# A change to a kernel

A Trainium2 kernel in Tile for eight cores. Each change is traced through the code before it is run; then its result is given, and at the end why.

## The inputs

From the reference program:

~~~python
D_MODEL = 1024
BATCH = 1
SEQ = 512
DEPTH = 1
HEAD_DIM = 64
A_HEADS = 8
A_KV = 2
A_GROUP = A_HEADS // A_KV
A_WINDOW = 128
B_HEADS = 8
B_KV = 2
B_GROUP = B_HEADS // B_KV
CMP_LEN = 32
CMP_STRIDE = 16
CMP_HIDDEN = 256
SLC_LEN = 64
SLC_TOPK = 16
B_WINDOW = 512
Q_BLOCK = 128
REL_BUCKETS = 32
REL_MAX_EXACT = 16
REL_MAX_DIST = 128
PEER_HEADS = 8
PEER_KEYS = 128
PEER_EXPERTS = PEER_KEYS * PEER_KEYS
PEER_QDIM = 256
PEER_HALF = PEER_QDIM // 2
PEER_TOPK = 16
PEER_CHUNK = 128
PLE_DIM = 256
EPS = 1e-6
A_QW = A_HEADS * HEAD_DIM
A_KVW = A_KV * HEAD_DIM
B_QW = B_HEADS * HEAD_DIM
B_KVW = B_KV * HEAD_DIM
IN_SPLIT_SIZES = (A_QW, A_KVW, A_KVW, B_QW, B_KVW, B_KVW, B_KVW, B_KVW, B_KVW, B_KVW, 3 * B_HEADS, 2 * D_MODEL)
IN_COLS = sum(IN_SPLIT_SIZES)
kernel_name = "hybrid_swa_nsa_peer_block"
_drawn_inputs = setup_float32
def setup_float32(seed: int = 0) -> dict:
    key = jax.random.key(0)
    ks = jax.random.split(key, 32)
    f32 = jnp.float32
    def nrm(k, shape, scale):
        return jax.random.normal(k, shape, f32) * scale
    L, D = DEPTH, D_MODEL
    return {
        'x': nrm(ks[0], (BATCH, SEQ, D), 1.0),
        'p': nrm(ks[1], (DEPTH, BATCH, SEQ, PLE_DIM), 1.0),
        'g_mix': 1.0 + nrm(ks[2], (L, D), 0.05),
        'w_in': nrm(ks[3], (L, D, IN_COLS), D ** -0.5),
        'a_sink': nrm(ks[4], (L, A_KV, A_GROUP), 0.5),
        'rel_bias': nrm(ks[5], (REL_BUCKETS, A_HEADS + B_HEADS), 0.5),
        'cmp_pos': nrm(ks[6], (L, CMP_LEN, HEAD_DIM), 0.1),
        'cmp_k_w1': nrm(ks[7], (L, CMP_LEN * HEAD_DIM, CMP_HIDDEN), (CMP_LEN * HEAD_DIM) ** -0.5),
        'cmp_k_w2': nrm(ks[8], (L, CMP_HIDDEN, HEAD_DIM), CMP_HIDDEN ** -0.5),
        'cmp_v_w1': nrm(ks[9], (L, CMP_LEN * HEAD_DIM, CMP_HIDDEN), (CMP_LEN * HEAD_DIM) ** -0.5),
        'cmp_v_w2': nrm(ks[10], (L, CMP_HIDDEN, HEAD_DIM), CMP_HIDDEN ** -0.5),
        'w_up_a': nrm(ks[11], (L, A_QW, D), A_QW ** -0.5),
        'w_up_b': nrm(ks[12], (L, B_QW, D), B_QW ** -0.5),
        'w_o': nrm(ks[13], (L, D, D), D ** -0.5),
        'g_ffn': 1.0 + nrm(ks[14], (L, D), 0.05),
        'peer_wq': nrm(ks[15], (L, D, PEER_HEADS * PEER_QDIM), D ** -0.5),
        'peer_k1': nrm(ks[16], (L, PEER_KEYS, PEER_HALF), PEER_HALF ** -0.5),
        'peer_k2': nrm(ks[17], (L, PEER_KEYS, PEER_HALF), PEER_HALF ** -0.5),
        'peer_u': nrm(ks[18], (L, PEER_EXPERTS, D), D ** -0.5),
        'peer_v': nrm(ks[19], (L, PEER_EXPERTS, D), 0.5),
        'g_ple': 1.0 + nrm(ks[20], (L, D), 0.05),
        'w_ple_gate': nrm(ks[21], (L, D, D), D ** -0.5),
        'w_ple': nrm(ks[22], (L, PLE_DIM, D), PLE_DIM ** -0.5),
        'g_final': 1.0 + nrm(ks[23], (D,), 0.05),
    }
def setup_float32(seed=0):
    import zlib
    import numpy as np
    out = dict(_drawn_inputs(seed))
    spreads = {}
    factors = {'a_sink': 6.374, 'g_ple': 6.548}
    for name, (base, spread) in spreads.items():
        noise = np.random.default_rng([zlib.crc32(name.encode()), seed]).standard_normal(out[name].shape)
        drawn = base * np.exp(spread * noise) if base else spread * noise
        out[name] = __import__('jax').numpy.asarray(drawn.astype(out[name].dtype))
    for name, factor in factors.items():
        out[name] = (out[name] * factor).astype(out[name].dtype)
    return out
def setup_inputs():
    return {k: jnp.asarray(v).astype(jnp.bfloat16) for k, v in setup_float32(0).items()}
~~~

## The kernel

This version passes the check below. Parts that the changes do not touch are left out, as marked.

~~~python
import numpy as np
import ml_dtypes
import concourse.bass as bass
import concourse.tile as tile
from concourse import mybir
from concourse.kernels.custom_comms.mesh import tile_mesh_einops_device
F32 = mybir.dt.float32
BF = mybir.dt.bfloat16
FH = mybir.dt.float16
I32 = mybir.dt.int32
ACT = mybir.ActivationFunctionType
ALU = mybir.AluOpType
AX = mybir.AxisListType
CORES = ("core_a", "core_b", "hbm")
GROUPS = [list(range(8))]
NEG = -1.0e30
# ... lines 17 to 29 left out
def _bias_select():
    sel = np.zeros((33, 2, 384), np.float32)
    for m in range(384):
        d = 255 - m
        if d >= 0:
            b = _bucket_of(d)
            sel[b, 0, m] = 1.0
            if d < 128:
                sel[b, 1, m] = 1.0
            else:
                sel[32, 1, m] = NEG
        else:
            sel[32, 0, m] = NEG
            sel[32, 1, m] = NEG
    return sel.astype(ml_dtypes.bfloat16)
def kernel(tc, ins, outs):
    nc = tc.nc
    out = outs[0]
    pid = nc.partition_id()
    grp = nc.snap(pid // 4, min_val=0, max_val=1)
    x = ins["x"][0]
# ... lines 51 to 61 stand in the diff
        def tp_tile(shape, name, dt=BF):
# ... lines 63 to 78 stand in the diff
        wcol(192, grp * 64 + 1536, 64)
# ... lines 80 to 108 stand in the diff
        def preload(func):
            nc.scalar.activation(junk[:], eps[:], func)
        preload(ACT.Sqrt)
        ident = con.tile([128, 128], BF, name="ident")
# ... lines 113 to 157 stand in the diff
        xo = con.tile([64, 1024], BF, name="xo", tag="c_d")
# ... lines 159 to 192 stand in the diff
            nc.scalar.activation(rstd[:, n:n + 1], ssq[:, n:n + 1], ACT.Sqrt, bias=eps[:], scale=1.0 / 1024)
# ... lines 194 to 204 stand in the diff
            for c in range(8):
                nc.tensor.matmul(pz[:], lhsT=wz[:, c, c0:c0 + m], rhs=hT[:, c, :], start=(c == 0), stop=(c == 7))
            return pz
        qT = con.tile([128, 512], FH, name="qT", tag="c_a")
        kT = con.tile([128, 512], FH, name="kT", tag="c_e")
        kwT = con.tile([128, 512], FH, name="kwT", tag="c_f")
        pz = proj(0, 128)
# ... lines 212 to 217 stand in the diff
                v = src.rearrange("d (b l2) -> d b l2", l2=2)[:, :, l2]
                for lh in range(2):
                    vv = v[:, lh * 8:lh * 8 + 31 * 8].rearrange("d (b l) -> d l b", l=8)
                    nc.vector.tensor_tensor(
                        out=cin[l2 * 64:(l2 + 1) * 64, j, lh * 8:(lh + 1) * 8, :], in0=vv,
                        in1=posT[:, lh * 8:(lh + 1) * 8, l2:l2 + 1].to_broadcast((64, 8, 31)), op=ALU.add)
        pz = proj(256, 128)
        nc.scalar.copy(kwT[64:128, :], pz[64:128, :])
# ... lines 226 to 228 left out
        vnat = con.tile([128, 4, 192], FH, name="vnat", tag="c_i")
        eg = con.tile([128, 4, 3], F32, name="eg")
        osn = con.tile([128, 8, 64], FH, name="osn")
        PTc = con.tile([31, 4, 128], FH, name="PTc")
        vc = con.tile([31, 64], FH, name="vc")
        kcT = con.tile([128, 31], FH, name="kcT")
# ... lines 235 to 239 left out
        def scores(i):
            nk, k0, na = geo(i)
            qs = slice(i * 128, (i + 1) * 128)
            mx = wk.tile([128, 3], F32, name=f"mx{i}", tag="mx")
            den = wk.tile([128, 3], F32, name=f"den{i}", tag="den")
            P = Pt[i] = wk.tile([128, 1288], FH, name=f"P{i}", tag="P")
            st_[i] = den
            jobs = (
                (0, 0, nk, bB[:, 512 - nk:512], qT[64:128, qs], kT[64:128, 0:nk], nk),
                (1, nk, nk, bB[:, 512 - nk:512], qT[64:128, qs], kwT[64:128, 0:nk], nk),
                (2, 2 * nk, na + 1, bA[:, 256 - na:257], qT[0:64, qs], kT[0:64, k0:nk], na),
            )
            for b, o, w, bias, q_, k_, kn in jobs:
                s_ = mm_tile([128, w], f"s{i}_{b}")
                nc.tensor.matmul(s_[:], lhsT=ident[:], rhs=bias, start=True, stop=False, skip_group_check=True)
                nc.tensor.matmul(s_[:, 0:kn], lhsT=q_, rhs=k_, start=False, stop=True, skip_group_check=True)
                nc.vector.tensor_reduce(mx[:, b:b + 1], s_[:], axis=AX.X, op=ALU.max, negate=True)
                nc.scalar.activation(P[:, o:o + w], s_[:], ACT.Exp, bias=mx[:, b:b + 1], accum_out=den[:, b:b + 1])
        def scale_p(i):
            nk, k0, na = geo(i)
            den, P = st_[i], Pt[i]
            nc.vector.tensor_mul(den[:, 0:2], den[:, 0:2], eg[:, i, 1:3])
            nc.vector.reciprocal(den[:], den[:])
            for b, o, w in ((0, 0, nk), (1, nk, nk), (2, 2 * nk, na)):
                nc.vector.tensor_scalar_mul(P[:, o:o + w], P[:, o:o + w], den[:, b:b + 1])
        def trans(i):
            nk, k0, na = geo(i)
            nb = (2 * nk + na) // 128
            P = Pt[i]
            PT = PTt[i] = wk.tile([128, 10, 128], FH, name=f"PT{i}", tag="PT")
            for b0 in range(0, nb, 8):
                n_ = min(8, nb - b0)
                pt = tp_tile([128, n_, 128], f"pt{i}_{b0}", FH)
                for b in range(n_):
                    nc.tensor.transpose(pt[:, b, :], P[:, (b0 + b) * 128:(b0 + b + 1) * 128], idh[:])
                h_ = max(n_ // 2, 1)
                nc.vector.tensor_copy(PT[:, b0:b0 + h_, :], pt[:, 0:h_, :])
                if n_ > h_:
                    nc.scalar.copy(PT[:, b0 + h_:b0 + n_, :], pt[:, h_:n_, :])
        def pv_(i):
            nk, k0, na = geo(i)
            PT, n = PTt[i], i + 1
            ops = sm_tile([128, 128], f"ops{i}")
            for kb in range(n):
                nc.tensor.matmul(ops[64:128, :], lhsT=vnat[:, kb, 64:128], rhs=PT[:, kb, :], start=(kb == 0), stop=False)
                nc.tensor.matmul(ops[64:128, :], lhsT=vnat[:, kb, 128:192], rhs=PT[:, n + kb, :], start=False, stop=False)
            nc.tensor.matmul(ops[64:128, :], lhsT=vc[:], rhs=PTc[:, i, :], start=False, stop=True)
            for kb in range(na // 128):
                nc.tensor.matmul(ops[0:64, :], lhsT=vnat[:, k0 // 128 + kb, 0:64], rhs=PT[:, 2 * n + kb, :],
                                 start=(kb == 0), stop=(kb == na // 128 - 1))
# ... lines 290 to 296 stand in the diff
            nc.scalar.copy(vnat[:, n, :], pv[:, 0:192])
            nc.scalar.activation(eg[:, n, :], pv[:, 192:216].rearrange("p (j h) -> p j h", h=8)[:, :, bass.ds(pid, 1)],
# ... lines 299 to 310 stand in the diff
        nc.vector.tensor_mul(h2_[:], hv[:], hv[:])
# ... lines 312 to 322 stand in the diff
        nc.scalar.mul(kcT[64:128, :], kcps[64:128, :], 0.5)
        vcps = sm_tile([31, 64], "vcps")
# ... lines 325 to 332 stand in the diff
                             stop=(i == 3), skip_group_check=True)
        mxc = con.tile([128, 4], F32, name="mxc")
        dnc = con.tile([128, 4], F32, name="dnc")
        pcf = con.tile([128, 4, 32], F32, name="pcf")
        pch = con.tile([128, 4, 32], FH, name="pch")
# ... lines 338 to 386 stand in the diff
        kkT = con.tile([128, 2, 128], BF, name="kkT")
        nc.vector.tensor_copy(kkT[:], kkps[:])
        pps = tp_tile([128, 2, 64], "pps")
        for j in range(2):
# ... lines 391 to 398 stand in the diff
            ya = mm_tile([128, 4, 64], f"ya{h}")
            yb = sm_tile([128, 4, 64], f"yb{h}")
# ... lines 401 to 407 stand in the diff
                    nc.tensor.matmul(yb[:, c, :], lhsT=wup[64:128, r, cc], rhs=orc[64:128, r, :], start=(r == 0), stop=(r == 7))
            mixa = wk.tile([128, 4, 64], F32, name="mixa", tag="k2", bufs=4)
            mixb = wk.tile([128, 4, 64], F32, name="mixb", tag="k2", bufs=4)
# ... lines 411 to 416 stand in the diff
            for k in range(8):
                nc.tensor.matmul(x2p[:, c, :], lhsT=wo[:, k, c * 128:(c + 1) * 128], rhs=mix[:, k, :],
                                 start=False, stop=(k == 7))
        def b3(ap2):
            return ap2.unsqueeze(1).to_broadcast((128, 8, 64))
        def gb(g, n=8):
            return g.unsqueeze(2).to_broadcast((128, n, 64))
        x2T = con.tile([128, 8, 64], F32, name="x2T")
        h2T = con.tile([128, 8, 64], FH, name="h2T")
        sq = wk.tile([128, 8, 64], BF, name="sq", tag="k2", bufs=4)
# ... lines 427 to 432 stand in the diff
        rs = wk.tile([128, 64], F32, name="rs")
        nc.scalar.activation(rs[:], st[:], ACT.Sqrt, bias=eps[:], scale=1.0 / 1024)
        nc.vector.reciprocal(rs[:], rs[:])
# ... lines 436 to 454 stand in the diff
                    g4 = 2 * q4 + g2
                    nc.tensor.matmul(sps[:, f, g2, :], lhsT=pq[:, f, 2 * g4:2 * g4 + 2, :].rearrange("p a t -> p (a t)"),
                                     rhs=kkT[:, f, :], start=True, stop=True)
            sp = wk.tile([128, 4, 128], F32, name=f"sp{q4}", tag="k2", bufs=4)
            nc.vector.scalar_tensor_tensor(out=sp[:].bitcast(I32), in0=sps[:].rearrange("p f g n -> p (f g) n").bitcast(I32), scalar=-128,
                                           in1=iota_i[:].unsqueeze(1).to_broadcast((128, 4, 128)),
                                           op0=ALU.bitwise_and, op1=ALU.bitwise_or)
            sp2 = wk.tile([128, 4, 128], F32, name=f"sp2{q4}", tag="k2", bufs=4)
            vs = [V[:, f, 2 * q4 + g2, :] for f in range(2) for g2 in range(2)]
            for n in range(4):
                nc.vector.max(out=vs[n][:, 0:8], in_=sp[:, n, :])
            for n in range(4):
# ... lines 467 to 481 stand in the diff
        cand = con.tile([128, 4, 54], F32, name="cand", tag="c_g")
        pay = con.tile([128, 4, 54], I32, name="pay", tag="c_h0")
        o = 0
        for a0, a1, nb in ((0, 1, 16), (1, 2, 8), (2, 4, 5), (4, 8, 3), (8, 16, 1)):
            na = a1 - a0
            shp = (128, 4, na, nb)
            for dst, src, op in ((cand, V, ALU.add), (pay, Ix, ALU.bitwise_or)):
                nc.vector.tensor_tensor(
                    out=dst[:, :, o:o + na * nb].rearrange("p g (a b) -> p g a b", b=nb),
                    in0=src[:, 0, :, a0:a1].unsqueeze(3).to_broadcast(shp),
                    in1=src[:, 1, :, 0:nb].unsqueeze(2).to_broadcast(shp), op=op)
            o += na * nb
        SC = con.tile([128, 4, 16], F32, name="SC")
        SP = con.tile([128, 4, 16], F32, name="SP")
        def top16(dst, src, nm):
            c2 = wk.tile([128, 4, 54], F32, name=f"c2{nm}", tag="c2", bufs=1)
            for g4 in range(4):
                nc.vector.max(out=dst[:, g4, 0:8], in_=src[:, g4, :])
            for g4 in range(4):
                nc.vector.match_replace(out=c2[:, g4, :], in_to_replace=dst[:, g4, 0:8], in_values=src[:, g4, :], imm_value=-3.0e38)
# ... lines 502 to 511 left out
        candi = cand[:].bitcast(I32)
        nc.vector.scalar_tensor_tensor(out=candi, in0=candi, scalar=-16384, in1=pay[:], op0=ALU.bitwise_and, op1=ALU.bitwise_or)
        top16(SP, cand, "b")
        SPi = SP[:].bitcast(I32)
        i1i = con.tile([128, 4, 16], I32, name="i1i")
        i2i = con.tile([128, 4, 16], I32, name="i2i")
# ... lines 518 to 522 left out
        Xm = con.tile([128, 3, 2, 64], FH, name="Xm", tag="c_h1")
        nc.gpsimd.memset(Xm[:], 0.0)
        for hp in range(2):
            pr = slice(hp * 64, hp * 64 + 64)
            v4 = lambda q: Xm[pr, q, hp, :].rearrange("p (g k) -> p g k", g=4)
# ... lines 528 to 533 stand in the diff
        T3 = con.tile([128, 3, 64], FH, name="T3", tag="c_i")
        nc.vector.tensor_copy(T3[:], tps[:])
        ohm = big.tile([128, 2, 2, 128, 16], FH, name="ohm", tag="t16d")
# ... lines 537 to 542 stand in the diff
            nc.vector.tensor_tensor(out=oh[:, 0], in0=iota_r[:], in1=tb(0), op=ALU.is_equal)
            nc.vector.tensor_tensor(out=oh[:, 0], in0=oh[:, 0], in1=tb(2), op=ALU.mult)
            nc.vector.tensor_tensor(out=oh[:, 1], in0=iota_r[:], in1=tb(1), op=ALU.is_equal)
            for t4 in range(4):
                gp = sm_tile([128, 4, 128], f"gp{q}_{t4}")
                for tt in range(4):
                    t = t4 * 4 + tt
# ... lines 550 to 574 stand in the diff
        snds = big.tile([128, 4, 8, 2, 64], FH, name="snds", tag="t16b")
        rcvs = big.tile([128, 4, 8, 2, 64], FH, name="rcvs", tag="t8a")
        sgp = tp_tile([128, 8, 64], "sgp", F32)
        st3 = tp_tile([128, 64], "st3", F32)
# ... lines 579 to 590 stand in the diff
                    nc.scalar.copy(snds[:, h, :, d, :], op_[:].rearrange("p (s t) -> p s t", s=8))
            tile_mesh_einops_device(tc, rcvs[:, h].rearrange("p r d t -> p r (d t)"), snds[:, h].rearrange("p s d t -> p s (d t)"),
                                    rearrange="R P S F -> S P R F", replica_groups=GROUPS)
        def sum_piece(h):
            sp_ = sm_tile([128, 2, 64], f"xs{h}")
            for r in range(8):
                nc.tensor.matmul(sp_[:], lhsT=idh[:], rhs=rcvs[:, h, r], start=(r == 0), stop=(r == 7))
            ks = slice(2 * h, 2 * h + 2)
            nc.vector.tensor_add(x3T[:, ks, :], sp_[:], x2T[:, ks, :])
            nc.vector.tensor_tensor(out=g3[:, ks, :], in0=x3T[:, ks, :], in1=gb(gple[:, ks], 2), op=ALU.mult)
            nc.scalar.activation(sq3[:, ks, :], x3T[:, ks, :], ACT.Square)
            for k in (2 * h, 2 * h + 1):
                nc.tensor.matmul(st3[:], lhsT=ones[:], rhs=sq3[:, k, :], start=(k == 0), stop=(k == 7), skip_group_check=True)
            for k in (2 * h, 2 * h + 1):
                for c in range(8):
# ... lines 606 to 611 stand in the diff
        sum_piece(3)
        rs3 = wk.tile([128, 64], F32, name="rs3", tag="rs")
# ... lines 614 to 616 left out
        sg = wk.tile([128, 8, 64], F32, name="sg", tag="k2", bufs=4)
        nc.vector.tensor_tensor(out=sg[:], in0=sgp[:], in1=b3(rs3[:]), op=ALU.mult)
        nc.scalar.activation(sg[:], sg[:], ACT.Tanh, scale=0.5)
        preload(ACT.Sqrt)
        x4T = wk.tile([128, 8, 64], F32, name="x4T", tag="k2", bufs=4)
        nc.vector.scalar_tensor_tensor(out=sg[:], in0=sg[:], scalar=1.0, in1=pwT[:], op0=ALU.add, op1=ALU.mult)
        nc.vector.tensor_add(x4T[:], sg[:], x3T[:])
        sq4 = wk.tile([128, 8, 64], BF, name="sq4", tag="k2", bufs=4)
        nc.scalar.activation(sq4[:], x4T[:], ACT.Square)
        yT = wk.tile([128, 8, 64], F32, name="yT", tag="k2", bufs=4)
        nc.vector.tensor_tensor(out=yT[:], in0=x4T[:], in1=gb(gfin), op=ALU.mult)
        st4 = sm_tile([64, 1], "st4")
        for c in range(8):
            nc.tensor.matmul(st4[:], lhsT=sq4[:, c, :], rhs=ones[:, 0:1], start=(c == 0), stop=(c == 7))
        rs4 = wk.tile([64, 1], F32, name="rs4")
# ... lines 632 to 645 stand in the diff
~~~

## The check

Each version is built for the chip and then run in the instruction-level simulator with its race detector on. The run must end, and the outputs must be finite and agree with the reference within bounds. A version can fail by a data race, a semaphore race, a deadlock, NaN or inf, wrong values, a read of memory that it has not written, or a refusal by the build. The simulator fills memory that was never written with NaN and refuses most reads of bytes that still belong to an earlier tile. Tile gives a tile its slot at its first write; tiles of one tag take their slots in the order in which the code first writes them, while other ready work may be reordered; a deadlock over slots is found when the kernel is built.

## Change 1, to the kernel above

~~~diff
--- before.py
+++ after.py
@@ -51,11 +51,14 @@
     w_in = ins["w_in"][0]
     def kp(ap, p=128):
         return ap.rearrange("(c p) n -> p c n", p=p)
+    E = mybir.EngineType
+    SYNC = mybir.DependencyInfo(mybir.DependencyClass.Sync, mybir.DependencyReason.DATA)
     with (
         tc.sbuf_pool(name="big", bufs=1) as big,
         tc.sbuf_pool(name="con", bufs=1) as con,
         tc.sbuf_pool(name="wk", bufs=2) as wk,
         tc.psum_pool(name="ps", bufs=1) as ps,
+        tc.manual_schedule(engines={E.PE, E.Activation, E.DVE, E.SP}),
     ):
         def mm_tile(shape, name):
             return ps.tile(shape, F32, name=name, tag="mm", bufs=3)
@@ -63,16 +66,33 @@
             return ps.tile(shape, dt, name=name, tag="tp", bufs=3)
         def sm_tile(shape, name):
             return ps.tile(shape, F32, name=name, tag="sm", bufs=2)
+        def after(ins, dep):
+            tc.add_manual_dep(ins.ins, dep.ins.name, SYNC, reason="keep the DMA queue short")
+        bulk = []
+        def ld(out_, in_, gate=None, depth=None):
+            ins = nc.sync.dma_start(out=out_, in_=in_)
+            if depth is not None and len(bulk) >= depth:
+                after(ins, bulk[-depth])
+            if gate is not None:
+                after(ins, gate)
+            bulk.append(ins)
+            return ins
+        rel = con.tile([32, 16], BF, name="rel")
+        nc.scalar.dma_start(out=rel[:], in_=ins["rel_bias"][:, :])
+        sel_d = nc.inline_tensor(_bias_select(), name="bias_select")
+        sel = con.tile([33, 2, 384], BF, name="sel", tag="c_g")
+        nc.scalar.dma_start(out=sel[:], in_=sel_d[:])
+        grow = con.tile([32, 128], BF, name="grow")
+        nc.scalar.dma_start(out=grow[0:8, :], in_=ins["g_mix"][0].rearrange("(c p) -> c p", p=128))
+        for j, nm in ((1, "g_ffn"), (2, "g_ple")):
+            nc.gpsimd.dma_start(out=grow[8 * j:8 * j + 8, :], in_=ins[nm][0].rearrange("(c p) -> c p", p=128))
+        nc.gpsimd.dma_start(out=grow[24:32, :], in_=ins["g_final"][:].rearrange("(c p) -> c p", p=128))
         x_sb = big.tile([128, 4, 1024], BF, name="x_sb", tag="t8a")
         for n in range(4):
-            nc.sync.dma_start(out=x_sb[:, n, :], in_=x[n * 128:(n + 1) * 128, :])
-        grow = con.tile([32, 128], BF, name="grow")
-        for j, nm in enumerate(("g_mix", "g_ffn", "g_ple")):
-            nc.gpsimd.dma_start(out=grow[8 * j:8 * j + 8, :], in_=ins[nm][0].rearrange("(c p) -> c p", p=128))
-        nc.gpsimd.dma_start(out=grow[24:32, :], in_=ins["g_final"][:].rearrange("(c p) -> c p", p=128))
+            ld(x_sb[:, n, :], x[n * 128:(n + 1) * 128, :])
         wz = big.tile([128, 8, 920], BF, name="wz", tag="t16d")
         def wcol(dst, src, n):
-            nc.sync.dma_start(out=wz[:, :, dst:dst + n], in_=kp(w_in[:, bass.ds(src, n)]))
+            ld(wz[:, :, dst:dst + n], kp(w_in[:, bass.ds(src, n)]))
         wcol(0, pid * 64, 64)
         wcol(64, pid * 64 + 768, 64)
         wcol(128, grp * 64 + 512, 64)
@@ -80,29 +100,55 @@
         wcol(256, grp * 64 + 1280, 64)
         wcol(320, grp * 64 + 1792, 64)
         wcol(384, grp * 64 + 1408, 64)
-        w1 = big.tile([128, 2, 16, 256], BF, name="w1", tag="t16a")
-        nc.sync.dma_start(out=w1[:, 0], in_=kp(ins["cmp_k_w1"][0]))
         wcol(448, grp * 64 + 640, 64)
         wcol(512, grp * 64 + 1664, 64)
         wcol(576, grp * 64 + 1920, 64)
-        nc.sync.dma_start(out=wz[:, :, 640:664], in_=kp(w_in[:, 2048:2072]))
-        nc.sync.dma_start(out=w1[:, 1], in_=kp(ins["cmp_v_w1"][0]))
+        ld(wz[:, :, 640:664], kp(w_in[:, 2048:2072]))
+        w1 = big.tile([128, 2, 16, 256], BF, name="w1", tag="t16a")
+        for j, nm in enumerate(("cmp_k_w1", "cmp_v_w1")):
+            for c in range(4):
+                ld(w1[:, j, 4 * c:4 * c + 4], kp(ins[nm][0][c * 512:(c + 1) * 512]), depth=4)
         w2 = con.tile([128, 2, 2, 64], BF, name="w2")
-        nc.sync.dma_start(out=w2[:, 0], in_=kp(ins["cmp_k_w2"][0]))
-        nc.sync.dma_start(out=w2[:, 1], in_=kp(ins["cmp_v_w2"][0]))
-        wcol(664, pid * 128 + 2072, 128)
-        wcol(792, pid * 128 + 3096, 128)
-        tabs = con.tile([33, 2], BF, name="tabs")
-        nc.vector.memset(tabs[32:33, :], 1.0)
-        nc.gpsimd.dma_start(out=tabs[0:32, 0:1], in_=ins["rel_bias"][:, bass.ds(pid, 1)])
-        nc.gpsimd.dma_start(out=tabs[0:32, 1:2], in_=ins["rel_bias"][:, bass.ds(pid + 8, 1)])
-        sel_d = nc.inline_tensor(_bias_select(), name="bias_select")
-        sel = con.tile([33, 2, 384], BF, name="sel", tag="c_g")
-        nc.gpsimd.dma_start(out=sel[:], in_=sel_d[:])
-        pos_sb = con.tile([32, 64], BF, name="pos_sb")
-        nc.gpsimd.dma_start(out=pos_sb[:], in_=ins["cmp_pos"][0])
-        sink1 = con.tile([128, 1], BF, name="sink1")
-        nc.gpsimd.dma_start(out=sink1[:], in_=ins["a_sink"][0].to_broadcast((128, 1)))
+        ld(w2[:, 0], kp(ins["cmp_k_w2"][0]))
+        ld(w2[:, 1], kp(ins["cmp_v_w2"][0]))
+        u_d = ins["peer_u"][0]
+        uT = big.tile([128, 16, 8, 128], BF, name="uT")
+        us = {}
+        def load_u(e, gate=None):
+            if e in (0, 1, 2, 3, 8, 9, 10, 11):
+                us[e] = wk.tile([128, 1024], BF, name=f"us{e}", tag="us", bufs=4)[:]
+            elif e == 4:
+                t = big.tile([128, 4, 1024], BF, name="us4", tag="t8a")
+                for k in range(4):
+                    us[4 + k] = t[:, k]
+            elif e == 12:
+                t = big.tile([128, 4, 1024], BF, name="us12", tag="t8b")
+                for k in range(4):
+                    us[12 + k] = t[:, k]
+            ld(us[e], u_d[e * 128:(e + 1) * 128, :], depth=3, gate=gate)
+        def tr_u(e, eng):
+            ups = tp_tile([128, 8, 128], f"ups{e}")
+            for c in range(8):
+                nc.tensor.transpose(ups[:, c, :], us[e][:, c * 128:(c + 1) * 128], ident[:])
+            if eng == "a":
+                nc.scalar.copy(uT[:, e], ups[:])
+            else:
+                nc.vector.tensor_copy(uT[:, e], ups[:])
+        for e in range(4):
+            load_u(e)
+        wup = big.tile([128, 8, 1024], BF, name="wup", tag="t16b")
+        for j, nm in enumerate(("w_up_a", "w_up_b")):
+            for c in range(4):
+                ld(wup[64 * j:64 * j + 64, 2 * c:2 * c + 2], kp(ins[nm][0][c * 128:(c + 1) * 128], 64), depth=3)
+        wo = big.tile([128, 8, 1024], BF, name="wo", tag="t16c")
+        for c in range(0, 8, 2):
+            ld(wo[:, c:c + 2], kp(ins["w_o"][0][c * 128:(c + 2) * 128]), depth=2)
+        for c in range(2):
+            for j in range(2):
+                ld(wz[:, 4 * c:4 * c + 4, 664 + 128 * j:792 + 128 * j],
+                   kp(w_in[c * 512:(c + 1) * 512, bass.ds(pid * 128 + 2072 + 1024 * j, 128)]), depth=3)
+        for e in range(4, 8):
+            load_u(e)
         eps = con.tile([128, 1], F32, name="eps")
         nc.vector.memset(eps[:], EPS)
         junk = con.tile([128, 1], F32, name="junk")
@@ -113,45 +159,45 @@
         nc.vector.memset(ident[:], 1.0)
         nc.gpsimd.affine_select(out=ident[:], in_=ident[:], pattern=[[-1, 128]], compare_op=ALU.is_equal,
                                 fill=0.0, base=0, channel_multiplier=1)
+        ones = con.tile([128, 128], BF, name="ones")
+        nc.vector.memset(ones[:], 1.0)
+        cmask = con.tile([128, 4, 32], BF, name="cmask")
+        nc.vector.memset(cmask[:], 0.0)
+        nc.gpsimd.affine_select(out=cmask[:], in_=cmask[:], pattern=[[128, 4], [-16, 32]], compare_op=ALU.is_ge,
+                                fill=NEG, base=-31, channel_multiplier=1)
+        nc.gpsimd.memset(cmask[:, :, 31:32], -1.0e29)
+        iota_i = con.tile([128, 128], I32, name="iota_i")
+        nc.gpsimd.iota(iota_i[:], pattern=[[1, 128]], base=0, channel_multiplier=0)
         idh = con.tile([128, 128], FH, name="idh")
         nc.vector.tensor_copy(idh[:], ident[:])
         idf = con.tile([128, 128], F32, name="idf")
         nc.vector.tensor_copy(idf[:], ident[:])
         id2 = con.tile([128, 64], FH, name="id2")
         nc.vector.tensor_add(id2[:], ident[:, 0:64], ident[:, 64:128])
-        ones = con.tile([128, 128], BF, name="ones")
-        nc.vector.memset(ones[:], 1.0)
-        iota_i = con.tile([128, 128], I32, name="iota_i")
-        nc.gpsimd.iota(iota_i[:], pattern=[[1, 128]], base=0, channel_multiplier=0)
-        cmask = con.tile([128, 4, 32], BF, name="cmask")
-        nc.vector.memset(cmask[:], 0.0)
-        nc.gpsimd.affine_select(out=cmask[:], in_=cmask[:], pattern=[[128, 4], [-16, 32]], compare_op=ALU.is_ge,
-                                fill=NEG, base=-31, channel_multiplier=1)
-        nc.gpsimd.memset(cmask[:, :, 31:32], -1.0e29)
-        gps = tp_tile([128, 32], "gps")
-        nc.tensor.transpose(gps[:], grow[:], ident[0:32, 0:32])
-        gT = con.tile([128, 32], F32, name="gT")
-        nc.vector.tensor_copy(gT[:], gps[:])
-        gmix, gffn, gple, gfin = (gT[:, 8 * j:8 * j + 8] for j in range(4))
+        pos_sb = con.tile([32, 64], BF, name="pos_sb")
+        nc.gpsimd.dma_start(out=pos_sb[:], in_=ins["cmp_pos"][0])
+        sink1 = con.tile([128, 1], BF, name="sink1")
+        nc.gpsimd.dma_start(out=sink1[:], in_=ins["a_sink"][0].to_broadcast((128, 1)))
         tabb = con.tile([33, 2, 128], BF, name="tabb")
-        for j in range(2):
-            nc.vector.tensor_copy(tabb[:, j, :], tabs[:, j:j + 1].to_broadcast((33, 128)))
+        nc.vector.memset(tabb[32:33], 1.0)
+        nc.vector.tensor_copy(tabb[0:32, 0, :], rel[:, bass.ds(pid, 1)].to_broadcast((32, 128)))
+        nc.vector.tensor_copy(tabb[0:32, 1, :], rel[:, bass.ds(pid + 8, 1)].to_broadcast((32, 128)))
         bA = con.tile([128, 257], BF, name="bA")
         bB = con.tile([128, 512], BF, name="bB")
-        for j in range(2):
+        erow = []
+        for j in (1, 0):
             eps_ps = sm_tile([128, 384], f"eps_ps{j}")
             nc.tensor.matmul(eps_ps[:], lhsT=tabb[:, j, :], rhs=sel[:, 1 - j, :], start=True, stop=True)
-            erow = con.tile([128, 384], BF, name=f"erow{j}", tag=f"c_h{j}")
-            nc.vector.tensor_copy(erow[:], eps_ps[:])
+            er = con.tile([128, 384], BF, name=f"erow{j}", tag=f"c_h{j}")
+            nc.vector.tensor_copy(er[:], eps_ps[:])
             scr = nc.dram_tensor(f"bias_scr{j}", [128, 384], BF, kind="Internal")
-            nc.gpsimd.dma_start(out=scr[:], in_=erow[:])
+            nc.gpsimd.dma_start(out=scr[:], in_=er[:])
             skew = bass.AP(tensor=scr, offset=127, ap=[[383, 128], [1, 256]])
             if j == 0:
                 nc.gpsimd.dma_start(out=bA[:, 0:256], in_=skew)
-                nc.vector.tensor_copy(bA[:, 256:257], sink1[:])
             else:
                 nc.gpsimd.dma_start(out=bB[:, 256:512], in_=skew)
-                nc.vector.tensor_copy(bB[:, 0:256], erow[:, 0:1].to_broadcast((128, 256)))
+                nc.vector.tensor_copy(bB[:, 0:256], er[:, 0:1].to_broadcast((128, 256)))
         kk = con.tile([128, 2, 128], BF, name="kk")
         nc.gpsimd.dma_start(out=kk[:, 0], in_=ins["peer_k1"][0])
         nc.gpsimd.dma_start(out=kk[:, 1], in_=ins["peer_k2"][0])
@@ -159,34 +205,17 @@
         nc.gpsimd.dma_start(out=xo[:], in_=x[bass.ds(pid * 64, 64), :])
         p_sb = con.tile([64, 256], BF, name="p_sb")
         nc.gpsimd.dma_start(out=p_sb[:], in_=ins["p"][0, 0])
-        posps = tp_tile([64, 32], "posps")
-        nc.tensor.transpose(posps[:], pos_sb[:], ident[0:32, 0:32])
-        posT = con.tile([64, 16, 2], F32, name="posT")
-        nc.vector.tensor_copy(posT[:], posps[:].rearrange("p (a b) -> p a b", b=2))
-        u_d = ins["peer_u"][0]
-        uT = big.tile([128, 16, 8, 128], BF, name="uT")
-        us = {}
-        def load_u(e):
-            us[e] = wk.tile([128, 1024], BF, name=f"us{e}", tag="us", bufs=4)
-            nc.sync.dma_start(out=us[e][:], in_=u_d[e * 128:(e + 1) * 128, :])
-        def tr_u(e, eng):
-            ups = tp_tile([128, 8, 128], f"ups{e}")
-            for c in range(8):
-                nc.tensor.transpose(ups[:, c, :], us[e][:, c * 128:(c + 1) * 128], ident[:])
-            if eng == "a":
-                nc.scalar.copy(uT[:, e], ups[:])
-            else:
-                nc.vector.tensor_copy(uT[:, e], ups[:])
-            if e + 4 < 16:
-                load_u(e + 4)
-        for e in range(4):
-            load_u(e)
-        wup = big.tile([128, 8, 1024], BF, name="wup", tag="t16b")
-        nc.sync.dma_start(out=wup[0:64], in_=kp(ins["w_up_a"][0], 64))
-        nc.sync.dma_start(out=wup[64:128], in_=kp(ins["w_up_b"][0], 64))
+        gps = tp_tile([128, 8], "gps")
+        nc.tensor.transpose(gps[:], grow[0:8, :], ident[0:8, 0:8])
+        gmix = con.tile([128, 8], F32, name="gmix")
+        nc.vector.tensor_copy(gmix[:], gps[:])
         hT = big.tile([128, 8, 512], FH, name="hT", tag="t8b")
         ssq = con.tile([128, 4], F32, name="ssq")
         rstd = con.tile([128, 4], F32, name="rstd")
+        xps = {}
+        def x_evac(n):
+            nc.vector.tensor_tensor(out=hT[:, :, n * 128:(n + 1) * 128], in0=xps[n][:],
+                                    in1=gmix[:].unsqueeze(2).to_broadcast((128, 8, 128)), op=ALU.mult)
         for n in range(4):
             xsq = wk.tile([128, 1024], BF, name="xsq", tag="k2", bufs=4)
             nc.scalar.activation(xsq[:], x_sb[:, n, :], ACT.Square, accum_out=ssq[:, n:n + 1])
@@ -194,11 +223,12 @@
             nc.vector.reciprocal(rstd[:, n:n + 1], rstd[:, n:n + 1])
             xn = wk.tile([128, 1024], FH, name="xn", tag="k2", bufs=4)
             nc.vector.tensor_scalar_mul(xn[:], x_sb[:, n, :], rstd[:, n:n + 1])
-            xps = tp_tile([128, 8, 128], f"xps{n}", FH)
+            xps[n] = tp_tile([128, 8, 128], f"xps{n}", FH)
             for c in range(8):
-                nc.tensor.transpose(xps[:, c, :], xn[:, c * 128:(c + 1) * 128], idh[:])
-            nc.vector.tensor_tensor(out=hT[:, :, n * 128:(n + 1) * 128], in0=xps[:],
-                                    in1=gmix.unsqueeze(2).to_broadcast((128, 8, 128)), op=ALU.mult)
+                nc.tensor.transpose(xps[n][:, c, :], xn[:, c * 128:(c + 1) * 128], idh[:])
+            if n:
+                x_evac(n - 1)
+        x_evac(3)
         preload(ACT.Exp)
         def proj(c0, m):
             pz = mm_tile([m, 512], f"pz{c0}")
@@ -212,6 +242,11 @@
         nc.scalar.mul(qT[:], pz[:], 0.125)
         pz = proj(128, 128)
         nc.scalar.copy(kT[:], pz[:])
+        posps = tp_tile([64, 32], "posps")
+        nc.tensor.transpose(posps[:], pos_sb[:], ident[0:32, 0:32])
+        posT = con.tile([64, 16, 2], F32, name="posT")
+        nc.vector.tensor_copy(posT[:], posps[:].rearrange("p (a b) -> p a b", b=2))
+        nc.vector.tensor_copy(bA[:, 256:257], sink1[:])
         cin = con.tile([128, 2, 16, 31], FH, name="cin", tag="c_b")
         def fill_cmp(j, src):
             for l2 in range(2):
@@ -290,7 +325,7 @@
             nc.vector.tensor_copy(osn[:, 2 * i:2 * i + 2, :], ops[:].rearrange("p (s t) -> p s t", s=2))
         scores(3)
         for n in range(4):
-            pv = mm_tile([128, 216], f"pv{n}")
+            pv = sm_tile([128, 216], f"pv{n}")
             for c in range(8):
                 nc.tensor.matmul(pv[:], lhsT=hT[:, c, n * 128:(n + 1) * 128], rhs=wz[:, c, 448:664],
                                  start=(c == 0), stop=(c == 7))
@@ -299,12 +334,14 @@
                                  ACT.Exp, scale=-1.0)
         nc.vector.tensor_scalar_add(eg[:], eg[:], 1.0)
         scale_p(3)
-        hps = mm_tile([128, 2, 2, 32], "hps")
+        scores(2)
+        hps = sm_tile([128, 2, 2, 32], "hps")
         for j in range(2):
             for hh in range(2):
                 for lp in range(16):
                     nc.tensor.matmul(hps[:, j, hh, 0:31], lhsT=w1[:, j, lp, hh * 128:(hh + 1) * 128], rhs=cin[:, j, lp, :],
                                      start=(lp == 0), stop=(lp == 15))
+        trans(3)
         hv = con.tile([128, 4, 31], F32, name="hv")
         nc.vector.tensor_copy(hv[:], hps[:].rearrange("p a b c -> p (a b) c")[:, :, 0:31])
         h2_ = con.tile([128, 4, 31], F32, name="h2_")
@@ -312,11 +349,11 @@
         nc.vector.tensor_scalar(h2_[:], h2_[:], 0.044715, 1.0, op0=ALU.mult, op1=ALU.add)
         nc.vector.tensor_mul(h2_[:], h2_[:], hv[:])
         nc.scalar.activation(h2_[:], h2_[:], ACT.Tanh, scale=0.7978845608028654)
+        scale_p(2)
         hid = con.tile([128, 4, 31], FH, name="hid")
         nc.vector.scalar_tensor_tensor(out=hid[:], in0=h2_[:], scalar=1.0, in1=hv[:], op0=ALU.add, op1=ALU.mult)
-        scores(2)
-        trans(3)
-        scale_p(2)
+        tr_u(0, "a")
+        scores(1)
         kcps = sm_tile([128, 31], "kcps")
         for hh in range(2):
             nc.tensor.matmul(kcps[64:128, :], lhsT=w2[:, 0, hh, :], rhs=hid[:, hh, :], start=(hh == 0), stop=(hh == 1))
@@ -325,8 +362,9 @@
         for hh in range(2):
             nc.tensor.matmul(vcps[:], lhsT=hid[:, 2 + hh, :], rhs=w2[:, 1, hh, :], start=(hh == 0), stop=(hh == 1))
         nc.scalar.mul(vc[:], vcps[:], 0.5)
-        scores(1)
-        sc_ = mm_tile([128, 4, 32], "sc_")
+        trans(2)
+        scale_p(1)
+        sc_ = sm_tile([128, 4, 32], "sc_")
         nc.tensor.matmul(sc_[:], lhsT=ident[:], rhs=cmask[:], start=True, stop=False, skip_group_check=True)
         for i in range(4):
             nc.tensor.matmul(sc_[:, i, 0:31], lhsT=qT[64:128, i * 128:(i + 1) * 128], rhs=kcT[64:128, :], start=False,
@@ -338,49 +376,51 @@
         nc.vector.tensor_reduce(mxc[:], sc_[:], axis=AX.X, op=ALU.max)
         nc.vector.tensor_tensor(out=pcf[:], in0=sc_[:], in1=mxc[:].unsqueeze(2).to_broadcast((128, 4, 32)), op=ALU.subtract)
         nc.scalar.activation(pcf[:], pcf[:], ACT.Exp)
+        tr_u(1, "v")
+        scores(0)
         nc.vector.tensor_reduce(dnc[:], pcf[:], axis=AX.X, op=ALU.add)
         nc.vector.tensor_mul(dnc[:], dnc[:], eg[:, :, 0])
         nc.vector.reciprocal(dnc[:], dnc[:])
         nc.vector.tensor_tensor(out=pch[:], in0=pcf[:], in1=dnc[:].unsqueeze(2).to_broadcast((128, 4, 32)), op=ALU.mult)
-        tr_u(0, "v")
-        trans(2)
-        scale_p(1)
+        trans(1)
+        scale_p(0)
         pct = tp_tile([31, 4, 128], "pct", FH)
         for i in range(4):
             nc.tensor.transpose(pct[:, i, :], pch[:, i, 0:31], idh[:])
         nc.scalar.copy(PTc[:], pct[:])
-        scores(0)
+        tr_u(2, "v")
+        trans(0)
         pv_(3)
-        tr_u(1, "v")
+        pv_(2)
+        pv_(1)
+        pv_(0)
+        orc = con.tile([128, 8, 64], FH, name="orc")
+        tile_mesh_einops_device(tc, orc[:], osn[:], rearrange="R P S F -> S P R F", replica_groups=GROUPS)
         mgs = con.tile([128, 8, 2, 64], FH, name="mgs", tag="c_c")
         for j in range(2):
             pm = proj(664 + 128 * j, 128)
             em = wk.tile([128, 512], FH, name="em", tag="k2", bufs=4)
             nc.scalar.activation(em[:], pm[:], ACT.Tanh, scale=0.5)
             nc.vector.tensor_scalar(mgs[:, :, j, :], em[:].rearrange("p (s t) -> p s t", s=8), 0.5, 0.5, op0=ALU.mult, op1=ALU.add)
-            if j == 0:
-                trans(1)
-                scale_p(0)
-                pv_(2)
         mgr = con.tile([128, 8, 2, 64], FH, name="mgr")
         f3 = "p s a t -> p s (a t)"
         tile_mesh_einops_device(tc, mgr[:].rearrange(f3), mgs[:].rearrange(f3), rearrange="R P S F -> S P R F",
-                                replica_groups=GROUPS)
-        trans(0)
-        pv_(1)
-        tr_u(2, "v")
-        pv_(0)
+                                replica_groups=GROUPS, stream="m")
         preload(ACT.Sqrt)
-        orc = con.tile([128, 8, 64], FH, name="orc")
-        tile_mesh_einops_device(tc, orc[:], osn[:], rearrange="R P S F -> S P R F", replica_groups=GROUPS)
-        wo = big.tile([128, 8, 1024], BF, name="wo", tag="t16c")
-        nc.sync.dma_start(out=wo[:], in_=kp(ins["w_o"][0]))
-        wqh = []
-        for j in range(2):
-            wqh.append(big.tile([128, 8, 1024], BF, name=f"wq{j}", tag=f"t16{'ef'[j]}"))
-            nc.sync.dma_start(out=wqh[j][:], in_=kp(ins["peer_wq"][0])[:, :, j * 1024:(j + 1) * 1024])
-        for e in range(3, 8):
+        wqh = [big.tile([128, 8, 1024], BF, name=f"wq{j}", tag=f"t16{'ef'[j]}") for j in range(2)]
+        def load_wq(j, gate=None):
+            for c in range(0, 8, 2):
+                ld(wqh[j][:, c:c + 2], kp(ins["peer_wq"][0])[:, c:c + 2, j * 1024:(j + 1) * 1024], depth=2, gate=gate)
+        load_wq(0)
+        for e in range(8, 11):
+            load_u(e)
+        for e in range(3, 7):
             tr_u(e, "v" if e % 2 else "a")
+        gps3 = tp_tile([128, 32], "gps3")
+        nc.tensor.transpose(gps3[:], grow[:], ident[0:32, 0:32])
+        gT = con.tile([128, 32], F32, name="gT")
+        nc.vector.tensor_copy(gT[:], gps3[:])
+        gffn, gple, gfin = (gT[:, 8 * j:8 * j + 8] for j in (1, 2, 3))
         kkps = tp_tile([128, 2, 128], "kkps")
         for j in range(2):
             nc.tensor.transpose(kkps[:, j, :], kk[:, j, :], ident[:])
@@ -391,8 +431,6 @@
             nc.tensor.transpose(pps[:, j, :], p_sb[:, j * 128:(j + 1) * 128], ident[0:64, 0:64])
         pT = con.tile([128, 2, 64], BF, name="pT")
         nc.vector.tensor_copy(pT[:], pps[:])
-        iota_r = big.tile([128, 128, 16], FH, name="iota_r", tag="t8b")
-        nc.gpsimd.tensor_copy(iota_r[:], iota_i[:].unsqueeze(2).to_broadcast((128, 128, 16)))
         mix = con.tile([128, 8, 64], FH, name="mix")
         for h in range(2):
             cs = slice(4 * h, 4 * h + 4)
@@ -401,7 +439,9 @@
             for c in range(4):
                 cc = slice((4 * h + c) * 128, (4 * h + c + 1) * 128)
                 for r in range(8):
-                    nc.tensor.matmul(ya[:, c, :], lhsT=wup[0:64, r, cc], rhs=orc[0:64, r, :], start=(r == 0), stop=(r == 7))
+                    y0 = nc.tensor.matmul(ya[:, c, :], lhsT=wup[0:64, r, cc], rhs=orc[0:64, r, :], start=(r == 0), stop=(r == 7))
+                    if h + c + r == 0:
+                        first_y = y0
             for c in range(4):
                 cc = slice((4 * h + c) * 128, (4 * h + c + 1) * 128)
                 for r in range(8):
@@ -411,6 +451,11 @@
             nc.vector.tensor_mul(mixa[:], ya[:], mgr[:, cs, 0, :])
             nc.vector.tensor_mul(mixb[:], yb[:], mgr[:, cs, 1, :])
             nc.vector.tensor_add(mix[:, cs, :], mixa[:], mixb[:])
+        load_wq(1, gate=first_y)
+        load_u(11)
+        for e in range(12, 16):
+            load_u(e)
+        tr_u(7, "a")
         x2p = mm_tile([128, 8, 64], "x2p")
         for c in range(8):
             nc.tensor.matmul(x2p[:, c, :], lhsT=xo[:, c * 128:(c + 1) * 128], rhs=ident[0:64, 0:64], start=True, stop=False)
@@ -427,6 +472,7 @@
         nc.scalar.activation(sq[:], x2p[:], ACT.Square)
         xg = wk.tile([128, 8, 64], F32, name="xg", tag="k2", bufs=4)
         nc.vector.tensor_tensor(out=xg[:], in0=x2p[:], in1=gb(gffn), op=ALU.mult)
+        tr_u(8, "v")
         st = sm_tile([128, 64], "st_ffn")
         for c in range(8):
             nc.tensor.matmul(st[:], lhsT=ones[:], rhs=sq[:, c, :], start=(c == 0), stop=(c == 7))
@@ -436,19 +482,22 @@
         nc.vector.tensor_tensor(out=h2T[:], in0=xg[:], in1=b3(rs[:]), op=ALU.mult)
         nc.scalar.copy(x2T[:], x2p[:])
         preload(ACT.Gelu_apprx_tanh)
+        tr_u(9, "a")
+        tr_u(10, "v")
+        tr_u(11, "v")
         hall = big.tile([128, 8, 8, 64], FH, name="hall", tag="t8a")
         tile_mesh_einops_device(tc, hall[:].rearrange("p r c t -> p r (c t)"), h2T[:].rearrange("p c t -> p (c t)"),
                                 repeat="R P F -> S P R F", replica_groups=GROUPS)
         pq = con.tile([128, 2, 8, 64], FH, name="pq", tag="c_a")
         V = con.tile([128, 2, 4, 16], F32, name="V")
-        for q4 in range(2):
+        def q_half(q4):
             qp = sm_tile([128, 8, 64], f"qp{q4}")
             for jj in range(8):
                 for c in range(8):
                     nc.tensor.matmul(qp[:, jj, :], lhsT=wqh[q4][:, c, jj * 128:(jj + 1) * 128], rhs=h2T[:, c, :],
                                      start=(c == 0), stop=(c == 7))
             nc.scalar.copy(pq[:, :, q4 * 4:(q4 + 1) * 4, :], qp[:].rearrange("p (h f) t -> p f h t", f=2))
-        for q4 in range(2):
+        def s_half(q4):
             sps = tp_tile([128, 2, 2, 128], f"rs{q4}", F32)
             for f in range(2):
                 for g2 in range(2):
@@ -467,15 +516,29 @@
                 nc.vector.match_replace(out=sp2[:, n, :], in_to_replace=vs[n][:, 0:8], in_values=sp[:, n, :], imm_value=-3.0e38)
             for n in range(4):
                 nc.vector.max(out=vs[n][:, 8:16], in_=sp2[:, n, :])
+        q_half(0)
+        tr_u(12, "v")
+        tr_u(13, "a")
+        s_half(0)
+        q_half(1)
+        tr_u(14, "a")
+        s_half(1)
+        tr_u(15, "a")
+        iota_r = big.tile([128, 128, 16], FH, name="iota_r", tag="t8b")
+        nc.gpsimd.tensor_copy(iota_r[:], iota_i[:].unsqueeze(2).to_broadcast((128, 128, 16)))
         act = big.tile([128, 16, 512], FH, name="act", tag="t16e")
         def act_e(e):
             ap_ = mm_tile([128, 8, 64], f"ap{e}")
             for c in range(8):
-                nc.tensor.matmul(ap_[:], lhsT=uT[:, e, c, :], rhs=hall[:, :, c, :], start=(c == 0), stop=(c == 7))
+                a0 = nc.tensor.matmul(ap_[:], lhsT=uT[:, e, c, :], rhs=hall[:, :, c, :], start=(c == 0), stop=(c == 7))
             nc.scalar.activation(act[:, e, :], ap_[:].rearrange("p r t -> p (r t)"), ACT.Gelu_apprx_tanh)
-        for e in range(8):
+            return a0
+        first_a = act_e(0)
+        v_h = [big.tile([128, 8, 1024], BF, name=f"v{j}", tag=t) for j, t in ((0, "t16a"), (1, "t16c"))]
+        for e in range(0, 16, 2):
+            ld(v_h[e // 8][:, e % 8:e % 8 + 2, :], kp(ins["peer_v"][0])[:, e:e + 2, :], depth=2, gate=first_a)
+        for e in range(1, 6):
             act_e(e)
-            tr_u(8 + e, "a")
         Ix = con.tile([128, 2, 4, 16], I32, name="Ix")
         nc.vector.tensor_scalar(Ix[:, 0], V[:, 0].bitcast(I32), 127, 7, op0=ALU.bitwise_and, op1=ALU.logical_shift_left)
         nc.vector.tensor_scalar(Ix[:, 1], V[:, 1].bitcast(I32), 127, None, op0=ALU.bitwise_and)
@@ -528,6 +591,7 @@
             nc.vector.tensor_copy(v4(0), i1i[pr])
             nc.vector.tensor_copy(v4(1), i2i[pr])
             nc.vector.tensor_tensor(out=v4(2), in0=ge[pr], in1=gs[pr].unsqueeze(2).to_broadcast((64, 4, 16)), op=ALU.mult)
+        act_e(6)
         tps = sm_tile([128, 3, 64], "tps")
         for q in range(3):
             nc.tensor.matmul(tps[:, q, :], lhsT=Xm[:, q].rearrange("p a b -> p (a b)"), rhs=id2[:], start=True, stop=True)
@@ -537,6 +601,8 @@
         Gs = big.tile([128, 4, 8, 16, 16], FH, name="Gs", tag="t16b")
         Gr = big.tile([128, 4, 8, 16, 16], FH, name="Gr", tag="t16f")
         f4 = "p s i t -> p s (i t)"
+        act_e(7)
+        act_e(8)
         for q in range(4):
             oh = ohm[:, q % 2]
             tb = lambda k: T3[:, k, 16 * q:16 * q + 16].unsqueeze(1).to_broadcast((128, 128, 16))
@@ -550,25 +616,19 @@
                     nc.tensor.matmul(gp[:, tt, :], lhsT=oh[:, 1, :, t], rhs=oh[:, 0, :, t], start=True, stop=True)
                 nc.scalar.copy(Gs[:, q, :, :, t4 * 4:t4 * 4 + 4].rearrange("p s i t -> p (s i) t"), gp[:].rearrange("p t i -> p i t"))
             tile_mesh_einops_device(tc, Gr[:, q].rearrange(f4), Gs[:, q].rearrange(f4), rearrange="R P S F -> S P R F", replica_groups=GROUPS)
-            act_e(8 + 2 * q)
-            act_e(9 + 2 * q)
-        v_h = [big.tile([128, 8, 1024], BF, name=f"v{j}", tag=t) for j, t in ((0, "t16a"), (1, "t16c"))]
-        for e in range(4):
-            nc.sync.dma_start(out=v_h[e // 2][:, 4 * (e % 2):4 * (e % 2) + 4, :], in_=kp(ins["peer_v"][0])[:, 4 * e:4 * e + 4, :])
+            for e in ((9, 10), (11, 12), (13,), (14, 15))[q]:
+                act_e(e)
         wple = big.tile([128, 2, 1024], BF, name="wple", tag="t8b")
-        nc.sync.dma_start(out=wple[:], in_=kp(ins["w_ple"][0]))
+        ld(wple[:], kp(ins["w_ple"][0]), depth=2)
         wg = big.tile([128, 8, 1024], BF, name="wg", tag="t16d")
-        nc.sync.dma_start(out=wg[:], in_=kp(ins["w_ple_gate"][0]))
-        pwp = sm_tile([128, 8, 64], "pwp")
-        for c in range(8):
-            for k in range(2):
-                nc.tensor.matmul(pwp[:, c, :], lhsT=wple[:, k, c * 128:(c + 1) * 128], rhs=pT[:, k, :], start=(k == 0), stop=(k == 1))
-        pwT = con.tile([128, 8, 64], F32, name="pwT", tag="c_c")
-        nc.scalar.mul(pwT[:], pwp[:], 0.5)
+        def w_mult(e, q0, q1):
+            a4 = act[:, e, :].rearrange("p (r q t) -> p r q t", r=8, q=4)[:, :, q0:q1, :]
+            nc.vector.tensor_mul(a4, a4, Gr[:, q0:q1, :, e, :].rearrange("p q r t -> p r q t"))
+        for e in range(16):
+            w_mult(e, 0, 2)
+        for e in range(16):
+            w_mult(e, 2, 4)
         preload(ACT.Sqrt)
-        for e in range(16):
-            a4 = act[:, e, :].rearrange("p (r q t) -> p r q t", r=8, q=4)
-            nc.vector.tensor_mul(a4, a4, Gr[:, :, :, e, :].rearrange("p q r t -> p r q t"))
         x3T = con.tile([128, 8, 64], F32, name="x3T", tag="c_b")
         g3 = con.tile([128, 8, 64], BF, name="g3", tag="c_e")
         sq3 = con.tile([128, 8, 64], BF, name="sq3", tag="c_f")
@@ -579,12 +639,14 @@
         zero = con.tile([128, 512], BF, name="zero", tag="c_a")
         nc.gpsimd.memset(zero[:], 0.0)
         nc.tensor.matmul(sgp[:].rearrange("p c t -> p (c t)"), lhsT=ident[:], rhs=zero[:], start=True, stop=False, skip_group_check=True)
+        last_o = []
         def out_piece(h):
             for d in range(2):
                 dc = 2 * h + d
                 op_ = mm_tile([128, 512], f"op{dc}")
                 for e in range(16):
-                    nc.tensor.matmul(op_[:], lhsT=v_h[e // 8][:, e % 8, dc * 128:(dc + 1) * 128], rhs=act[:, e, :], start=(e == 0), stop=(e == 15))
+                    o0 = nc.tensor.matmul(op_[:], lhsT=v_h[e // 8][:, e % 8, dc * 128:(dc + 1) * 128], rhs=act[:, e, :], start=(e == 0), stop=(e == 15))
+                last_o.append(o0)
                 if d == 0:
                     nc.vector.tensor_copy(snds[:, h, :, d, :], op_[:].rearrange("p (s t) -> p s t", s=8))
                 else:
@@ -606,6 +668,14 @@
                     nc.tensor.matmul(sgp[:, c, :], lhsT=wg[:, k, c * 128:(c + 1) * 128], rhs=g3[:, k, :],
                                      start=False, stop=(k == 7), skip_group_check=True)
         out_piece(0)
+        for c in range(0, 8, 2):
+            ld(wg[:, c:c + 2], kp(ins["w_ple_gate"][0][c * 128:(c + 2) * 128]), depth=2, gate=last_o[0])
+        pwp = sm_tile([128, 8, 64], "pwp")
+        for c in range(8):
+            for k in range(2):
+                nc.tensor.matmul(pwp[:, c, :], lhsT=wple[:, k, c * 128:(c + 1) * 128], rhs=pT[:, k, :], start=(k == 0), stop=(k == 1))
+        pwT = con.tile([128, 8, 64], F32, name="pwT", tag="c_c")
+        nc.scalar.mul(pwT[:], pwp[:], 0.5)
         for h in range(1, 4):
             out_piece(h)
             sum_piece(h - 1)
@@ -632,14 +702,15 @@
         nc.scalar.activation(rs4[:], st4[:], ACT.Sqrt, bias=eps[0:64], scale=1.0 / 1024)
         nc.vector.reciprocal(rs4[:], rs4[:])
         yo = con.tile([64, 1024], BF, name="yo", tag="c_d")
-        yall = big.tile([64, 8, 1024], BF, name="yall", tag="t16b")
+        yall = big.tile([64, 2, 8, 512], BF, name="yall", tag="t16b")
         for h in range(2):
             yps = mm_tile([64, 4, 128], f"yps{h}")
             for c in range(4):
                 nc.tensor.transpose(yps[:, c, :], yT[:, 4 * h + c, :], idf[:])
+            yh = yo[:, h * 512:(h + 1) * 512]
             if h == 0:
-                nc.vector.tensor_scalar_mul(yo[:, 0:512], yps[:].rearrange("p c d -> p (c d)"), rs4[:])
+                nc.vector.tensor_scalar_mul(yh, yps[:].rearrange("p c d -> p (c d)"), rs4[:])
             else:
-                nc.scalar.mul(yo[:, 512:1024], yps[:].rearrange("p c d -> p (c d)"), rs4[:])
-        tile_mesh_einops_device(tc, yall[:], yo[:], repeat="R P F -> S P R F", replica_groups=GROUPS)
-        nc.sync.dma_start(out=out[0].rearrange("(r t) d -> t r d", r=8), in_=yall[:])
+                nc.scalar.mul(yh, yps[:].rearrange("p c d -> p (c d)"), rs4[:])
+            tile_mesh_einops_device(tc, yall[:, h], yh, repeat="R P F -> S P R F", replica_groups=GROUPS, stream=f"y{h}")
+            nc.sync.dma_start(out=out[0].rearrange("(r t) d -> t r d", r=8)[:, :, h * 512:(h + 1) * 512], in_=yall[:, h])
~~~

### Trace

**Step 1. The diff, hunk by hunk.**
- 51/63: adds `tc.manual_schedule(engines={E.PE, E.Activation, E.DVE, E.SP})`, `after`, and `ld` with `gate`/`depth`. `rel` replaces part of `tabs`; `rel`, `sel` (tag `c_g`) and `grow[0:8]` load on the scalar queue.
- 80: `w1` loads in eight pieces. `load_u` puts us0-3 and us8-11 in tag `us` (4 slots), us4-7 in `t8a`, us12-15 in `t8b`. `wup`, `wo` and the last `wz` columns load early.
- 113/159: constants reordered, `tabb` built from `rel`, bias loop runs j = 1 then 0, `gmix` is its own tile, `x_evac` lags one trip.
- 194/212: lagged evacuation; `posps` and `bA[:, 256:257]` move down.
- 290 to 338: `pv`, `hps`, `sc_` move from tag `mm` to `sm`; `scores`, `trans`, `scale_p` and `tr_u` are interleaved anew; all four `pv_` calls come after `trans(0)`; the exchange of `osn` moves forward and the `mgs` one gets `stream="m"`.
- 391 to 467: `load_wq` in pieces, wq1 gated on `first_y`; `tr_u(7)` to `tr_u(15)` spread out; `q_half`/`s_half`; `iota_r` later.
- 528 to 606: `act_e` spread, `peer_v` gated on `first_a`, products split in two, `wg` gated on `last_o[0]`.
- 632: `yall` becomes `[64, 2, 8, 512]`, with two gathers and two stores.

**Step 2. Bias table.** Who fills `tabb`'s 33 rows before the matmul? `nc.vector.memset(tabb[32:33], 1.0)` fills row 32, and two copies from `rel` at `pid` and `pid + 8` fill rows 0-31 for both j. For j=1 the right side is `sel[:, 0]`, whose distances run past 128, matching branch B. The skew goes to `bB[:, 256:512]` and the broadcast of `er[:, 0:1]` to `bB[:, 0:256]`, giving all 512 columns. `bA` gets columns 0-255 from the skew and column 256 from `sink1`, before `scores(3)`.

**Step 3. Early loads into shared tags.** us4 takes `t8a` from `x_sb`. Its load is written in the code before the readers of `x_sb`. Can SP stall for ever there? The readers are the Square on ACT and `tensor_scalar_mul` on DVE. They need the four x loads, already ahead on SP, and constants. Nothing they need follows us4 on SP, so SP is only delayed. hT's last readers are `proj(664 + 128*j)`, whose wz pieces precede us4 on SP, so us12 in `t8b` also gets its turn. us8, us9 and us10 need us0, us1 and us2, consumed by `tr_u(0)`, `tr_u(1)` and `tr_u(2)`; us11 needs `tr_u(3)`. SP reaches us11 after wq1, gated on `first_y`, and `tr_u(11)` is later on PE. No cycle arises from these loads themselves.

**Step 4. Lagged x evacuation.** Tag `tp` has three slots. gps, xps0, xps1 fill them; xps2 takes gps's slot after the `gmix` copy; xps3 takes xps0's after `x_evac(0)`, which DVE issues on trip 1. For its slot on trip 3 PE waits only for that. `x_evac(3)` finishes hT before `proj(0, 128)`.

**Step 5. Slots of `P`, `mx`, `den` in the new order.** These live in `wk`, two slots. `scores(3)` and `scores(2)` take both. `scores(1)` needs P3 back: its last reader is `trans(3)`, written before it. den3's reader `scale_p(3)` is before too. `scores(0)` needs P2, read last by `trans(2)`, and den2, read by `scale_p(2)`; both precede. These two-slot tags work in the new order.

**Step 6. Slots of `PT`.** The line is `PT = PTt[i] = wk.tile([128, 10, 128], FH, name=f"PT{i}", tag="PT")`. It has no `bufs=`, so `tc.sbuf_pool(name="wk", bufs=2)` gives two slots. The diff does not alter it. Each PT is written by the copies in `trans` and read last by the matmuls in `pv_`.

The earlier code order was trans(3), trans(2), pv_(3), trans(1), pv_(2), trans(0), pv_(1), pv_(0): never more than two live. The new order is trans(3), trans(2), trans(1), trans(0), pv_(3), pv_(2), pv_(1), pv_(0).
- `trans(3)`: first write of PT3 takes slot 0.
- `trans(2)`: PT2 takes slot 1.
- `trans(1)`: PT1's first write, `nc.vector.tensor_copy(PT[:, b0:b0 + h_, :], pt[:, 0:h_, :])`, needs a free slot. PT3 is free only after `pv_(3)` has read `PT[:, kb, :]`, `PT[:, n + kb, :]` and `PT[:, 2 * n + kb, :]`; PT2 only after `pv_(2)`.

So the DVE copy of `trans(1)` waits for PE's `pv_(3)`.

**Step 7. Can PE reach `pv_(3)` while that copy waits?** On PE, between the two stand: the transposes of `trans(1)`, of `pct`, of `tr_u(2, "v")`, of `trans(0)`. `geo` is left out, but `pv_` shows n = i+1 blocks twice, and `trans` counts `(2 * nk + na) // 128` blocks. So i=1 has at least four blocks and at most the ten of the PT tile; it holds at least one `tp` slot.
- pt1_0 takes a `tp` slot and is not evacuated, since its copy waits.
- The `trans(1)` ACT copy, `nc.scalar.copy(PT[:, b0 + h_:...])`, writes PT1 too and waits. ACT's next copy, `nc.scalar.copy(PTc[:], pct[:])`, stands behind it, so pct is held.
- ups2 takes the third slot; its DVE evacuation is behind the stalled DVE copy.
- `trans(0)` asks for a fourth `tp` slot. All three are held, and PE stops before `pv_(3)`.

Even with more PSUM, `pv_(3)` itself reads `PTc[:, i, :]`, written by the ACT copy queued behind the stalled one. PE waits for ACT, ACT for slot PT, slot PT for PE.

**Step 8. Could reordering break the cycle?** If Tile were free to move ready work, the PTc copy and `pv_(3)` could go before the PT1 copies. The new context names PE, Activation and DVE, exactly the three engines in the cycle. The Trainium skill does not say what `manual_schedule` does; its name and the hand interleaving of this diff point to code order on those engines. Under code order the cycle does not depend on timing: PT1's copies come before `pv_(3)` in the code, and PT has two slots whatever the speeds.

**Step 9. The remaining places.** `pv`, `hps`, `sc_` in `sm` need one bank at most each ([128, 216] fp32 is 864 bytes), with two slots evacuated in turn. `act` takes `t16e` after wq0's reads in `q_half(0)`; Gr takes `t16f` after wq1's in `q_half(1)`. `v_h` replaces w1 and wo, both read earlier. `iota_r` takes `t8b` after `tr_u(15)` and is read by the one-hot compares only. `wple` follows it, and `pwp` now reads it after `out_piece(0)`. In the tail, each half of `yall` is written by its own gather and stored by its own DMA. The inside of `tile_mesh_einops_device` with `stream=` is unseen and no verdict rests on it.

**Step 10. Weighing.** One fault stands: four PT tiles are to be live in a tag with two slots, with the release behind the blocked instructions on PE, ACT and DVE. It is met while slots are assigned at build, ahead of any simulated value or race. The forecast is a deadlock over the `PT` slots; the doubt left is whether the scheduler may still move `pv_(3)` and the PTc copy ahead.

Verdict before the run: it deadlocks (chance of passing: 8 in 100).

### Result

The version deadlocked.

~~~text
concourse.bass_interp.DeadlockException: Deadlock detected!
Tile PT1_668 (needed by I-676, InstTensorCopy from kernel.py::311) is waiting for a slot of tag 'PT' of pool 'wk' (bufs=2); all of that tag's slots are held by PT2_606, PT3_539.
If the tiles on a line above must be live at the same time, raise bufs= for their tag or give some of them another tag.
Core 0, ins I-677, InstTensorCopy from kernel.py::313 deadlocked waiting for instruction I-676, InstTensorCopy from kernel.py::311 to complete in instruction I-677
Core 0, ins I-678, InstTensorTensor from kernel.py::296 deadlocked waiting for instruction I-676, InstTensorCopy from kernel.py::311 to start in instruction I-678
Core 0, ins I-679, InstReciprocal from kernel.py::297 deadlocked waiting for instruction I-678, InstTensorTensor from kernel.py::296 to complete in instruction I-679
Core 0, ins I-680, InstTensorScalarPtr from kernel.py::299 deadlocked waiting for instruction I-678, InstTensorTensor from kernel.py::296 to complete in instruction I-680
Core 0, ins I-680, InstTensorScalarPtr from kernel.py::299 deadlocked waiting for instruction I-679, InstReciprocal from kernel.py::297 to complete in instruction I-680
Core 0, ins I-681, InstTensorScalarPtr from kernel.py::299 deadlocked waiting for instruction I-678, InstTensorTensor from kernel.py::296 to complete in instruction I-681
Core 0, ins I-681, InstTensorScalarPtr from kernel.py::299 deadlocked waiting for instruction I-679, InstReciprocal from kernel.py::297 to complete in instruction I-681
Core 0, ins I-681, InstTensorScalarPtr from kernel.py::299 deadlocked waiting for instruction I-680, InstTensorScalarPtr from kernel.py::299 to start in instruction I-681
Core 0, ins I-682, InstTensorScalarPtr from kernels/tile_own
~~~

## Trying a fix

Steps 6 and 7 found it: PT1_668 is the first write of `trans(1)`, I-676 at line 311, while PT3_539 and PT2_606 hold both `PT` slots. I-677 at line 313 is the ACT half. The message is cut. The repair is to release PT3 and PT2 in time.

~~~diff
--- before.py
+++ after.py
@@ -383,5 +383,4 @@
         nc.vector.reciprocal(dnc[:], dnc[:])
         nc.vector.tensor_tensor(out=pch[:], in0=pcf[:], in1=dnc[:].unsqueeze(2).to_broadcast((128, 4, 32)), op=ALU.mult)
-        trans(1)
         scale_p(0)
         pct = tp_tile([31, 4, 128], "pct", FH)
@@ -389,8 +388,9 @@
             nc.tensor.transpose(pct[:, i, :], pch[:, i, 0:31], idh[:])
         nc.scalar.copy(PTc[:], pct[:])
+        pv_(3)
+        trans(1)
         tr_u(2, "v")
+        pv_(2)
         trans(0)
-        pv_(3)
-        pv_(2)
         pv_(1)
         pv_(0)
~~~

`pv_(3)` now follows the `PTc` copy and precedes `trans(1)`, and `pv_(2)` precedes `trans(0)`, so at most two PT tiles are live and no SBUF is added. P1 stays in its slot until `trans(1)`, and no later P asks for that slot. The `tp` and `sm` tiles are evacuated in code order. A second fault may still hide in the later exchanges, the gated loads or the two streams of the tail, whose inside is not printed. Chance of passing: 77 in 100.

The patched version passed the check.

The run confirms that the order of `PT` releases was the only fault the check met; the patched version was not run on a chip. The patch cures the fault. It gives up running `trans(1)` and `trans(0)` ahead of all four `pv_` calls. `bufs=4` on the `PT` tile would keep that order, but the two more tiles of SBUF do not fit beside the tiles already printed.

## Why change 1 failed

The rule is that a tile takes a slot of its tag at its first write and frees it after its last use. The first half comes from the terms of the check; the message shows the second at work, since PT3 and PT2, which `pv_(3)` and `pv_(2)` had still to read, held both slots. Before the change the same two slots sufficed, because the code wrote `trans(3)`, `trans(2)`, `pv_(3)`, `trans(1)`, `pv_(2)`, `trans(0)`: each new PT tile followed the last reader of the one whose slot it took.

On a chip. The build stops while the instructions are being ordered, so no program exists and nothing reaches a chip.

The trace in hindsight. Step 6 decided it, with the circle that Step 7 closed through `PTc`.

Step 1 is false where it says that the last `wz` columns load early: the old code issued `wcol(664, ...)` and `wcol(792, ...)` before us0 to us3, while the new pieces follow us0 to us3, `wup` and `wo` on SP. Nothing later rested on that.

Step 7's count of three held `tp` slots needs only that `trans(1)` holds at least one, which the printed lines give without `geo`; its second path, through `PTc`, needs no such count. Step 8 inferred from its name that `manual_schedule` keeps code order. I-678 waiting for I-676 "to start" bears that out for DVE, and the deadlock itself shows that `pv_(3)` was not moved ahead. The trace named no second fault, and the patched version showed none.

To carry over. When a change moves the consumers of a rotating tile behind several producers, count the tiles of that tag live at each first write against its `bufs`. Then check whether the reader that frees a slot stands behind the blocked write, through engines kept in code order or through the data that the reader needs.
